# A change to a kernel

A Trainium2 kernel in Tile. Each change is traced through the code before it is run; then its result is given, and at the end why.

## The inputs

From the reference program:

~~~python
D_MODEL = 2048
BATCH = 1
SEQ = 256
DEPTH = 2
DEC_BATCH = 8
DEC_SEQ = 8
PAST_LEN = 2048
PAGE_SIZE = 128
N_MIXERS = 2
N_CONV_LAYERS = (DEPTH + 1) // 2
N_ATTN_LAYERS = DEPTH // 2
CONV_WIDTH = 31
CONV_STATE = CONV_WIDTH - 1
WINDOWS = (128, 512, 2048)
DILATIONS = (1, 4, 16)
N_GROUPS = 3
HEAD_DIM = 128
HEADS_PER_GROUP = D_MODEL // (2 * HEAD_DIM)
GROUP_WIDTH = HEADS_PER_GROUP * HEAD_DIM
QKV_WIDTH = N_GROUPS * 3 * GROUP_WIDTH
D_FF = 4 * D_MODEL
RMS_EPS = 1e-6
LN_EPS = 1e-5
NEG_INF = -1e30
SCALE = HEAD_DIM ** -0.5
kernel_name = "conformer_conv_dilated_swa_hybrid_step"
_first_inputs = setup_inputs
_narrow_inputs = setup_inputs
~~~

The reference program's inputs, by name, type and shape:

~~~text
x_prompt: float32 [1, 256, 2048]
x_sample: float32 [8, 8, 2048]
state_conv: float32 [1, 8, 30, 2048]
cache_kv_w128: float32 [1, 8, 128, 2, 8, 128]
cache_kv_w512: float32 [1, 8, 512, 2, 8, 128]
cache_kv_w2048: float32 [1, 8, 2048, 2, 8, 128]
norm_mix: float32 [2, 2048]
norm_mlp: float32 [2, 2048]
norm_final: float32 [2048]
conv_w_pw1: float32 [1, 2048, 4096]
conv_b_pw1: float32 [1, 4096]
conv_w_dw: float32 [1, 31, 2048]
conv_b_dw: float32 [1, 2048]
conv_ln_g: float32 [1, 2048]
conv_ln_b: float32 [1, 2048]
conv_w_pw2: float32 [1, 2048, 2048]
conv_b_pw2: float32 [1, 2048]
attn_w_qkv: float32 [1, 2048, 9216]
attn_w_o: float32 [1, 1024, 2048]
mlp_w1: float32 [2, 2048, 8192]
mlp_w2: float32 [2, 8192, 2048]
~~~

## The kernel

This version passes the check below. Parts that the changes do not touch are left out, as marked.

~~~python
from contextlib import ExitStack
import concourse.bass as bass
import concourse.tile as tile
from concourse import mybir
from concourse._compat import with_exitstack
import concourse._compat as _compat
def _warn_once_fixed(msg, *args, **kwargs):
    kwargs.pop("level", None)
    pass
_compat.warn_once_per_call_stack = _warn_once_fixed
_compat.log.warn_once_per_call_stack = _warn_once_fixed
try:
# ... lines 13 to 16 left out
F32 = mybir.dt.float32
# ... lines 18 to 20 left out
OP = mybir.AluOpType
AX = mybir.AxisListType
D = 2048
KB = D // 128
SEQ = 256
NB = 8
NS = 8
T = SEQ + NB * NS
H = 8
G = 3
CW = 31
HALO = CW - 1
SEG = HALO + 8
NSEG = T // 8
RMS_EPS = 1e-6
LN_EPS = 1e-5
NEG = -1e30
# ... lines 38 to 44 stand in the diff
V_MIX = (0, 16)
V_MLP = (32, 48)
V_FIN = 64
V_BPW1 = 80
V_BDW = 112
V_LNG = 128
V_LNB = 144
V_BPW2 = 160
V_N = 176
C_ID = 0
C_I2 = 128
C_SEL = 192
C_MN = 200
# ... lines 58 to 64 stand in the diff
def decoder_step(ctx: ExitStack, tc: tile.TileContext, I, O):
    nc = tc.nc
    pe, act, dve, pool, sp = nc.tensor, nc.scalar, nc.vector, nc.gpsimd, nc.sync
    consts = ctx.enter_context(tc.tile_pool(name="consts", bufs=1))
    rings = ctx.enter_context(tc.tile_pool(name="rings", bufs=3))
    small = ctx.enter_context(tc.tile_pool(name="small", bufs=2))
    big = ctx.enter_context(tc.tile_pool(name="big", bufs=1))
    tmps = [tc.tile_pool(name="tmp", bufs=2)]
    tmp = tmps[0].__enter__()
    psum = ctx.enter_context(tc.tile_pool(name="psum", bufs=3, space=bass.MemoryType.PSUM))
    x = consts.tile([128, KB, T], F32, name="x")
    vecs = consts.tile([128, V_N], F32, name="vecs")
    act.dma_start(vecs[:, :V_BPW1], I["vecs"][:, :V_BPW1])
    ones = consts.tile([128, 128], F32, name="ones")
    pool.memset(ones, 1.0)
    cst = consts.tile([128, C_N], F32, name="cst")
    ident = cst[:, C_ID:C_ID + 128]
# ... lines 82 to 85 left out
    def mm_tile():
        return psum.tile([128, 512], F32, name="mm", bufs=3)
    def s_tile():
        return psum.tile([128, 512], F32, name="s", bufs=3)
    def o_tile():
        return psum.tile([128, 1024], F32, name="o", bufs=1)
    def load(src, units=16):
        raw = rings.tile([128, 2048], F32, name="raw", bufs=4)
        sp.dma_start(raw[:, :units * 128], src)
        return raw
    def split(raw, u0, units):
        n = units * 128
        wh = rings.tile([128, 1024], F32R, name="wh", bufs=4)
        wl = rings.tile([128, 1024], F32R, name="wl", bufs=4)
        r = raw[:, u0 * 128:u0 * 128 + n]
        act.activation(wh[:, :n], r, AF.Copy)
        dve.tensor_sub(wl[:, :n], r, wh[:, :n])
        return wh, wl
    class Chunk:
        def __init__(self, src, units=16):
            self.raw, self.units, self.parts = load(src, units), units, {}
        def part(self, p):
# ... lines 108 to 110 left out
        def __getitem__(self, u):
            wh, wl = self.part(u // 8)
# ... lines 113 to 115 left out
        wh, wl = w
        pe.matmul(ps, wh, xh, start=start, stop=False)
        pe.matmul(ps, wh, xl, start=False, stop=False)
        pe.matmul(ps, wl, xh, start=False, stop=stop)
    def split_in(hi, lo, src, scale=None):
        if scale is None:
            act.activation(hi, src, AF.Copy)
            dve.tensor_sub(lo, src, hi)
        else:
            act.activation(hi, src, AF.Copy, scale=scale)
            dve.scalar_tensor_tensor(lo, src, scale, hi, op0=OP.mult, op1=OP.subtract)
    tiny = consts.tile([128, 2], F32, name="tiny")
    def rsqrt(out, v, after=None, temps=None):
        if after is not None:
            act.activation(tiny[:, 0:1], after, AF.Sqrt)
        s, y = temps or (tmp.tile([128, T], F32, name="q", bufs=2) for _ in range(2))
        act.activation(s, v, AF.Sqrt)
        if after is not None:
# ... lines 134 to 136 left out
        dve.scalar_tensor_tensor(s, s, -0.5, v, op0=OP.mult, op1=OP.mult)
        dve.scalar_tensor_tensor(out, s, 1.5, y, op0=OP.add, op1=OP.mult)
    def tokens(acc, n, eps):
        ps = s_tile()
        rs = small.tile([128, 4, 4], F32, name="rs", bufs=1)
        v, y, u, w = (rs[:, i, :3] for i in range(4))
        dve.memset(rs, 1.0)
        for i in range(3):
            m = min(128, T - 128 * i)
            pe.matmul(ps[:m, i:i + 1], acc[:, 128 * i:128 * i + m], ones[:, :1], start=True, stop=True)
        dve.tensor_scalar(rs[:, 0, :2], ps[:, :2], 1.0 / n, eps, op0=OP.mult, op1=OP.add)
        dve.tensor_scalar(rs[:64, 0, 2:3], ps[:64, 2:3], 1.0 / n, eps, op0=OP.mult, op1=OP.add)
# ... lines 149 to 151 left out
        dve.scalar_tensor_tensor(w, u, -0.5, v, op0=OP.mult, op1=OP.mult)
        dve.scalar_tensor_tensor(u, w, 1.5, y, op0=OP.add, op1=OP.mult)
        dg = tmp.tile([128, T], F32, name="q", bufs=2)
        for i in range(3):
            m = min(128, T - 128 * i)
            dve.tensor_scalar(dg[:m, 128 * i:128 * i + m], ident[:m, :m], u[:m, i:i + 1], None, op0=OP.mult)
        pr = s_tile()
        for i in range(3):
            m = min(128, T - 128 * i)
            pe.matmul(pr[:, 128 * i:128 * i + m], ones[:m], dg[:m, 128 * i:128 * i + m], start=True, stop=True)
        return pr[:, :T]
    class Norm:
        def __init__(self, gain):
            self.gain = gain
            self.acc = small.tile([128, T], F32, name="acc", bufs=1)
            self.n = 0
        def add(self, kb, sq=None, eng=dve):
            if self.n == 0:
                act.activation(self.acc, x[:, kb], AF.Square)
            else:
                if sq is None:
                    sq = tmp.tile([128, T], F32, name="sq", bufs=2)
                act.activation(sq, x[:, kb], AF.Square)
                eng.tensor_add(self.acc, self.acc, sq)
            self.n += 1
# ... lines 177 to 194 left out
    if True:
# ... lines 196 to 198 left out
        al = big.tile([128, KB, T], F32R, name="al")
# ... lines 200 to 218 left out
        with tc.tile_pool(name="conv", bufs=1) as conv:
# ... lines 220 to 226 left out
                    sts[q] = conv.tile([128, 4, NB * HALO], F32, name="st", bufs=2)
# ... lines 228 to 242 left out
            def glu_steps(f):
                box = {}
                def half(j, k):
                    def go():
                        if f == 0:
                            if k == 0:
                                box[j] = conv.tile([128, T], F32, name="pacc", bufs=4)
                                dve.tensor_mul(box[j], ps0[j], r0)
                            return
                        if f == 1 and k == 0:
                            box["w"] = w1[j]
                            box[j] = mm_tile()[:, :T]
                        elif k == 0:
                            box["w"] = Chunk(I["pw1"][2 * f + j])
                            box[j] = mm_tile()[:, :T]
                        for kt in range(8 * k, 8 * k + 8):
                            mm3(box[j], box["w"][kt], ah[:, kt], al[:, kt], kt == 0, kt == KB - 1)
# ... lines 260 to 285 left out
            def tap_steps(fs):
# ... lines 287 to 313 left out
                def tap(k):
                    def go():
                        n = max(0, n_pe - PE_FIRST)
                        pool_taps(k)
                        pe_taps(PE_FIRST + n * k // n_dve, PE_FIRST + n * (k + 1) // n_dve)
                        for f in fs:
                            a = seg(box[f][:, :T])
                            if k:
                                dve.scalar_tensor_tensor(a, win(f, k), dw(f, k), a, op0=OP.mult, op1=OP.add)
                            elif f < 2:
                                dve.tensor_scalar(a, win(f, k), dw(f, k), None, op0=OP.mult)
                            else:
                                dve.scalar_tensor_tensor(a, win(f, k), dw(f, k), seg(negm), op0=OP.mult, op1=OP.add)
                    return go
                def end():
                    for f in fs:
# ... lines 330 to 332 left out
                        if f == 0:
                            ps = s_tile()
                            pe.matmul(ps[:, :T], ones, d[:, 0], start=True, stop=True)
                            act.activation(negm, ps[:, :T], AF.Copy, scale=-1.0 / 128)
                        if f < 2:
                            dve.tensor_add(d[:, f], d[:, f], negm)
                        sq = tmp.tile([128, T], F32, name="sq", bufs=2)
                        act.activation(sq, d[:, f], AF.Square)
                        pe.matmul(stats[:, :T], ones, d[:, f], start=(f == 0), stop=(f == KB - 1))
                        pe.matmul(stats[:, 512:512 + T], ones, sq, start=(f == 0), stop=(f == KB - 1))
# ... lines 343 to 345 left out
            for fs in units + [None]:
                main = [g for f in fs for g in glu_steps(f)] if fs else []
                weave(main, prev)
                prev = (tap_steps(fs) if fs[0] < KB - 2 else tap_steps(fs[:1]) + tap_steps(fs[1:])) if fs else []
        e1 = small.tile([128, T], F32, name="acc", bufs=1)
        v = tmp.tile([128, T], F32, name="sg", bufs=2)
        t = tmp.tile([128, T], F32, name="sq", bufs=2)
        act.activation(e1, stats[:, :T], AF.Copy, scale=1.0 / D)
        dve.tensor_scalar(v, stats[:, 512:512 + T], 1.0 / D, LN_EPS, op0=OP.mult, op1=OP.add)
        dve.tensor_mul(t, e1, e1)
        dve.tensor_sub(v, v, t)
        rstd = small.tile([128, T], F32, name="r", bufs=1)
        rsqrt(rstd, v, gates[-1][:, :1])
        dve.tensor_mul(e1, e1, rstd)
        tb = big.tile([128, KB, T], F32, name="bl")
        ps4 = [mm_tile()[:, :T] for _ in range(3)] + [s_tile()[:, :T]]
        def pw2a(q):
            if q < 0:
                return
            w = Chunk(I["pw2a"][q])
            for j in range(4):
                kt = 4 * q + j
                for ob in range(4):
                    mm3(ps4[ob], w[4 * j + ob], ah[:, kt], al[:, kt], kt == 0, kt == KB - 1)
        for kb in range(KB):
# ... lines 371 to 373 left out
            sg = tmp.tile([128, T], F32, name=("sg", "q", "sq")[kb % 3], bufs=2)
# ... lines 375 to 379 left out
            split_in(ah[:, kb], al[:, kb], t)
        bh = big.tile([128, KB, T], F32R, name="bh")
        bl = big.tile([128, KB, T], F32R, name="bl")
        norm = Norm(V_MLP[0])
        def pw2_out(ob, ps):
            dve.scalar_tensor_tensor(x[:, ob], ps, vec(V_BPW2 + ob), x[:, ob], op0=OP.add, op1=OP.add)
            norm.split(ob, bh, bl)
            norm.add(ob)
        pw2a(3)
        for ob in range(4):
            pw2_out(ob, ps4[ob])
        for ob in range(4, KB):
            w = Chunk(I["pw2b"][ob - 4])
            ps = mm_tile()[:, :T]
            for kt in range(KB):
                mm3(ps, w[kt], ah[:, kt], al[:, kt], kt == 0, kt == KB - 1)
            pw2_out(ob, ps)
    def product(src, hi, lo):
        w = Chunk(src)
        ps = mm_tile()[:, :T]
# ... lines 400 to 402 left out
    def four(src, ps4, hi, lo, norm):
        for q in range(4):
            w = Chunk(src[q])
            for j in range(4):
# ... lines 407 to 409 left out
                for ob in range(4):
                    mm3(ps4[ob], w[4 * j + ob], hi[:, kt], lo[:, kt], kt == 0, kt == KB - 1)
    def mlp(layer, norm, done):
        hh = big.tile([128, KB, T], F32R, name="ah")
        hl = big.tile([128, KB, T], F32R, name="al")
        for hc in range(4):
            ps4 = []
            for ob in range(KB):
                if layer == 1 and hc == 0 and ob < 4:
                    if ob == 0:
                        ps4 = [t_()[:, :T] for t_ in (mm_tile, mm_tile, s_tile, s_tile)]
                        four(I["w1a_1"], ps4, bh, bl, norm)
                    ps = ps4[ob]
                else:
                    ps = product(I[f"w1_{layer}"][hc * KB + ob], bh, bl)
                if hc == 0 and ob == 0 and layer == 0:
                    norm.finish()
                t = tmp.tile([128, T], F32, name="sg", bufs=2)
                q = tmp.tile([128, T], F32, name="q", bufs=2)
                dve.scalar_tensor_tensor(t, ps, 0.0, norm.r, op0=OP.max, op1=OP.mult)
                act.activation(q, t, AF.Square)
                split_in(hh[:, ob], hl[:, ob], q)
            for ob in range(KB):
                ps = product(I[f"w2_{layer}"][hc, ob], hh, hl)
                dve.tensor_add(x[:, ob], x[:, ob], ps)
                if hc == 3:
                    done(ob)
    nxt = Norm(V_MIX[1])
    def done0(ob):
        nxt.split(ob, bh, bl)
        nxt.add(ob)
    mlp(0, norm, done0)
    norm = nxt
    tmps[0].__exit__(None, None, None)
    tmp = None
# ... lines 445 to 455 stand in the diff
        B = {}
        def diag(g, c):
            z = zz[:, g * 1024 + c:g * 1024 + c + 1]
            return bass.AP(tensor=z.tensor, offset=z.offset, ap=[list(z.ap[0]), [136, 8], [1, 8]])
        class Stream:
            AHEAD = 3
            def __init__(self):
                self.todo, self.later = [], []
            def add(self, pe_, post=None, chunk=None, part=0):
                self.todo.append((pe_, post, chunk, part))
            def run(self):
                halves = []
                for _, _, c, p in self.todo:
                    if c is not None and (c, p) not in halves:
                        halves.append((c, p))
                order = []
                for c, _ in halves:
                    if c not in order:
                        order.append(c)
                nload = nsplit = 0
                def loads(upto):
                    nonlocal nload
                    while nload < min(upto, len(order)):
                        order[nload].load()
                        nload += 1
                for pe_, post, c, p in self.todo:
                    need = halves.index((c, p)) if c is not None else nsplit - 1 - self.AHEAD
                    while nsplit < min(need + 1 + self.AHEAD, len(halves)):
                        k, q = halves[nsplit]
                        loads(order.index(k) + 1)
# ... lines 486 to 493 stand in the diff
                for f in self.later:
                    f()
        class Late:
            def __init__(self, src, units=16):
                self.src, self.units, self.parts, self.raw = src, units, {}, None
                self.parts_n = -(-units // 8)
            def load(self):
                self.raw = load(self.src, self.units)
            def part(self, p):
                if p not in self.parts:
                    self.parts[p] = split(self.raw, 8 * p, min(8, self.units - 8 * p))
                return self.parts[p]
            def __getitem__(self, u):
                wh, wl = self.part(u // 8)
                c = (u % 8) * 128
                return wh[:, c:c + 128], wl[:, c:c + 128]
        def softmax_tail(S, m, rows):
            l = small.tile([128, 1], F32, name="l")
# ... lines 512 to 523 stand in the diff
                    v = B[h, 2, g]
                    E["vt", g] = ps = s_tile()
                    for kb in range(2):
                        pe.transpose(ps[:, kb * 128:kb * 128 + 128], v[:, kb * 128:kb * 128 + 128], ident)
                    pe.transpose(ps[:64, 256:384], v[:, SEQ:], ident)
                def post():
# ... lines 530 to 542 stand in the diff
                        pe.matmul(ps[:64, g * 64:g * 64 + 64], B[h, 0, g][:, SEQ:], B[h, 1, g][:, SEQ:], start=True,
                                  stop=True)
                def post():
                    E["S"] = S = ap.tile([64, NKEY + NNEW], F32, name="S")
# ... lines 547 to 554 stand in the diff
                def go():
                    if i == 1:
                        both = o_tile()
                    for gs in gss:
                        E["ps", i, gs] = ps = s_tile() if i == 0 else both[:, 512 * (gs[0] // 2):512 * (gs[0] // 2) + 512]
                        for a, g in enumerate(gs):
                            pe.matmul(ps[:, a * n:a * n + n], B[h, 0, g][:, i * 128:i * 128 + 128], B[h, 1, g][:, :n],
                                      start=True, stop=True)
                def post():
                    if i == 0:
                        sp_ = ap.tile([128, 1536], F32, name="Sp")
                        E["Sp"], E["ptp"] = sp_[:, :768], sp_[:, 768:].rearrange("p (a b) -> p a b", b=128)
                    S = E["Sp"]
                    done = 0
                    for gs in gss:
                        w = len(gs) * n
                        dve.tensor_add(S[:, done:done + w], E["ps", i, gs][:, :w], cb[:, off + done:off + done + w])
                        done += w
# ... lines 573 to 588 stand in the diff
                    for c in range(3 * n):
                        g, kb = divmod(c, n)
                        pe.matmul(ps[:, :128], E["vn"][:, g, kb], E["ptp"][:, c], start=(c == 0), stop=(c == 3 * n - 1))
# ... lines 592 to 604 stand in the diff
                    done = last and (k == 2 or p == 1)
                    def go():
                        if first and p == 0:
                            E["qk"] = ps = s_tile()
                            pe.matmul(ps[:, :n], idb, cb[:, B_MS + c0:B_MS + c0 + n], start=True, stop=False)
                        ps = E["qk"]
                        wh, wl = c.part(p)
                        for j in range(nb):
                            pe.matmul(ps[:, :n], qpad[:, g, b0 + j], wh[:, j * n:j * n + n], start=False, stop=False)
                            pe.matmul(ps[:, :n], qpad[:, g, b0 + j], wl[:, j * n:j * n + n], start=False,
                                      stop=(done and j == nb - 1))
                        if done:
                            E["out", k] = ps
                    def post():
                        ps, S = E["out", k], E["S"]
# ... lines 620 to 638 stand in the diff
                        c = (t0 + t) * 128
                        pe.transpose(ps[:, t * 64:t * 64 + 64], E["S"][:, c:c + 128], ident[:64, :64])
                def post():
# ... lines 642 to 649 stand in the diff
                        c = NKEY + g * 64
                        pe.transpose(ps[:64, g * 64:g * 64 + 64], E["S"][:, c:c + 64], ident[:64, :64])
# ... lines 652 to 661 stand in the diff
                        E["o"] = o_tile()
# ... lines 663 to 677 stand in the diff
                    for g in range(G):
# ... lines 679 to 723 stand in the diff
                c = Late(I["qkv"][h, j])
                box = {}
                def quarter(q, c=c, j=j, box=box):
                    def go():
                        if q == 0:
                            box["ps"] = mm_tile()[:, :T]
# ... lines 730 to 746 stand in the diff
                    quarter(q)
            return L
        def wo_steps():
            L = []
            for j in range(8):
                c = Late(I["woa"][j], 2 * HA)
                for a in range(2):
                    for q in range(2):
                        def go(j=j, a=a, c=c, q=q):
                            if q == 0:
                                B["wo", j, a] = mm_tile()[:, :T]
                            for k in range(4 * q, min(4 * q + 4, HA)):
                                mm3(B["wo", j, a], c[a * HA + k], oh[:, k], ol[:, k], k == 0, k == HA - 1)
                        def post(j=j, a=a):
# ... lines 761 to 784 stand in the diff
            ps = mm_tile()[:, :T]
# ... lines 786 to 792 stand in the diff
    fin = []
    def done1(ob):
        if ob == 0:
            fin.append(big.tile([128, KB, T], F32, name="bh"))
        xg = fin[0]
        nxt.add(ob)
        act.activation(xg[:, ob], x[:, ob], AF.Copy, scale=vec(V_FIN + ob))
# ... lines 800 to 802 left out
    r1 = small.tile([128, T], F32, name="r", bufs=1)
    act.activation(r1, pr, AF.Copy)
    for q in range(8):
        s2 = slice(2 * q, 2 * q + 2)
        (pool if q in (3, 6) else dve).tensor_tensor(xg[:, s2], xg[:, s2], r1[:, None, :].to_broadcast([128, 2, T]),
                                                     op=OP.mult)
        (act if q % 2 else sp).dma_start(O["y"][:, s2], xg[:, s2])
def _masks():
    import numpy as np
    import ml_dtypes
    cst = np.zeros((128, C_N), np.float32)
    cst[:, C_ID:C_ID + 128] = np.eye(128)
    cst[:, C_I2:C_I2 + 64] = np.concatenate([np.eye(64), np.eye(64)])
# ... lines 816 to 822 stand in the diff
        for s in range(NS):
            p = 8 * b + s
            for g in range(G):
                for s2 in range(s + 1):
                    if (s - s2) % DILATIONS[g] == 0:
# ... lines 828 to 834 stand in the diff
                if (q - k) % DILATIONS[g] == 0 and q - k <= WINDOWS[g]:
                    mp[q // 128, q % 128, g, k] = 0
# ... lines 837 to 843 stand in the diff
def _layout(i):
    import numpy as np
    c = np.ascontiguousarray
    def cols(v):
        return v.reshape(-1, 128).T
    def tiles(w):
        k, n = w.shape
        return w.reshape(k // 128, 128, n // 128, 128).transpose(2, 1, 0, 3)
    a = {}
    xs = np.concatenate([i["x_prompt"].reshape(SEQ, D), i["x_sample"].reshape(NB * NS, D)])
    a["xT"] = c(xs.reshape(T, KB, 128).transpose(2, 1, 0))
    wdw = i["conv_w_dw"][0].reshape(CW, KB, 128).transpose(2, 1, 0).reshape(128, KB * CW)
    a["vecs"] = c(np.concatenate(
        [cols(i["norm_mix"][0]), cols(i["norm_mix"][1]), cols(i["norm_mlp"][0]), cols(i["norm_mlp"][1]),
         cols(i["norm_final"]), cols(i["conv_b_pw1"][0]), cols(i["conv_b_dw"][0]), cols(i["conv_ln_g"][0]),
         cols(i["conv_ln_b"][0]), cols(i["conv_b_pw2"][0])], axis=1))
    a["wdw"] = c(wdw)
    a["st"] = c(i["state_conv"][0].reshape(NB, HALO, KB, 128).transpose(3, 2, 0, 1).reshape(128, KB, NB * HALO))
    pw1 = tiles(i["conv_w_pw1"][0])
    a["pw1"] = c(pw1.reshape(2, KB, 128, KB, 128).transpose(1, 0, 2, 3, 4).reshape(2 * KB, 128, 2048))
    pw2 = tiles(i["conv_w_pw2"][0])
    a["pw2a"] = c(pw2[:4].reshape(4, 128, 4, 4, 128).transpose(2, 1, 3, 0, 4).reshape(4, 128, 2048))
    a["pw2b"] = c(pw2[4:].reshape(12, 128, 2048))
    for n in range(2):
        w1 = tiles(i["mlp_w1"][n])
        a[f"w1_{n}"] = c(w1.reshape(64, 128, 2048))
# ... lines 870 to 877 stand in the diff
    k0 = i["cache_kv_w128"][0][:, :, 0]
    a["k0"] = c(k0.transpose(2, 3, 0, 1).reshape(H, 128, 1024))
# ... lines 880 to 893 stand in the diff
def kernel(**inputs):
    import numpy as np
# ... lines 896 to 902 stand in the diff
        decoder_step(tc, I, O)
    r = _run(nc, [arrays], core_ids=[0]).results[0]
    c = np.ascontiguousarray
    y = r["out_y"].transpose(2, 1, 0).reshape(T, D)
    cp = c(r["out_cp"].transpose(2, 1, 0).reshape(1, 1, HALO, D))
    cs = c(r["out_cs"].reshape(128, KB, NB, HALO).transpose(2, 3, 1, 0).reshape(1, NB, HALO, D))
    kv = r["out_kv"].transpose(2, 4, 1, 0, 3)
    out = [c(y[:SEQ].reshape(1, SEQ, D)), c(y[SEQ:].reshape(NB, NS, D)), cp, cs]
    for g in range(G):
        keep = min(WINDOWS[g], SEQ)
        out.append(c(kv[g, SEQ - keep:SEQ].reshape(1, 1, keep, 2, H, 128)))
        out.append(c(kv[g, SEQ:].reshape(1, NB, NS, 2, H, 128)))
    return tuple(out)
~~~

## The check

Each version is built for the chip and then run in the instruction-level simulator with its race detector on. The run must end, and the outputs must be finite and agree with the reference within bounds. A version can fail by a data race, a semaphore race, a deadlock, NaN or inf, wrong values, a read of memory that it has not written, or a refusal by the build. The simulator fills memory that was never written with NaN and refuses most reads of bytes that still belong to an earlier tile. Tile gives a tile its slot at its first write; tiles of one tag take their slots in the order in which the code first writes them, while other ready work may be reordered; a deadlock over slots is found when the kernel is built. The race detector takes semaphore waits and drains, with what follows from them, as order. Queue order serves between TensorE's matmuls and transposes, except in the row-tile case below; on another engine it does not order a compute instruction's write after an earlier compute instruction's read, whatever the distance. It also counts as data races, when nothing orders them, two engines on one PSUM bank and 32-partition quadrant, reads included; two matmuls from different row tiles of one tiling mode into one bank and quadrant; and two Pool instructions in which different Q7 cores both read or both write the same 16 partitions, the cores being counted from each operand's start partition. A wait on an engine's compute instruction covers its earlier compute instructions. Most reads of SBUF or PSUM bytes last written under another tensor's name are refused, padding included.

## Change 1, to the kernel above

~~~diff
--- before.py
+++ after.py
@@ -38,7 +38,9 @@
 SCALE = 128 ** -0.5
 WINDOWS = (128, 512, 2048)
 DILATIONS = (1, 4, 16)
-NKEY = 1664
+QKV_ORDER = ((0, 2), (2, 0), (2, 1), (2, 2), (1, 0), (1, 1), (1, 2), (0, 0), (0, 1))
+NKEY = 768
+NPE = 640
 NNEW = 192
 HA = 7
 PE_FIRST = 2
@@ -58,7 +60,7 @@
 C_N = C_MN + NNEW
 B_ID = 0
 B_MS = 128
-B_MP = B_MS + NKEY
+B_MP = B_MS + NPE
 B_N = B_MP + 1152
 CV_TAPS = {14: (11, 12), 15: (11, 12)}
 @with_exitstack
@@ -445,11 +447,12 @@
     with tc.tile_pool(name="attn", bufs=1) as ap:
         oo = big.tile([128, 2, H, T], F32R, name="ah")
         oh, ol = oo[:, 0], oo[:, 1]
-        zz = big.tile([128, 3 * 1024 + 13 * 128], F32R, name="al")
-        qpad = zz[:, :3072].rearrange("p (g b c) -> p g b c", g=3, b=NB)
-        pt = zz[:, 3072:].rearrange("p (t c) -> p t c", t=13)
-        dve.tensor_scalar(zz[:, :3072].rearrange("p (a b) -> p a b", b=128),
-                          ones[:, None, :].to_broadcast([128, 24, 128]), 0.0, None, op0=OP.mult)
+        zz = ap.tile([128, 2 * 1024 + 5 * 128], F32R, name="zz")
+        qpad = zz[:, :2048].rearrange("p (g b c) -> p g b c", g=2, b=NB)
+        pt = zz[:, 2048:].rearrange("p (t c) -> p t c", t=5)
+        dve.tensor_scalar(zz[:, :2048].rearrange("p (a b) -> p a b", b=128),
+                          ones[:, None, :].to_broadcast([128, 16, 128]), 0.0, None, op0=OP.mult)
+        spread = big.tile([128, 5, 1024], F32, name="al")
         cb = ap.tile([128, B_N], BF, name="cb")
         pool.dma_start(cb, I["cb"])
         idb = cb[:, B_ID:B_ID + 128]
@@ -486,8 +489,10 @@
                         k.part(q)
                         loads(order.index(k) + (5 if q == k.parts_n - 1 else 4))
                         nsplit += 1
-                    if pe_ is not None:
-                        pe_()
+                    if pe_ is None:
+                        post()
+                        continue
+                    pe_()
                     last, self.later = self.later, ([post] if post is not None else [])
                     for f in last:
                         f()
@@ -512,12 +517,51 @@
             act.activation(S, S, AF.Exp, bias=m[:rows], accum_out=l[:rows])
             dve.reciprocal(l[:rows], l[:rows])
             dve.tensor_scalar(S, S, l[:rows], None, op0=OP.mult)
-        def side(h):
+        todo = []
+        def add(pos, pe_, post=None, chunk=None, part=0):
+            todo.append((pos, len(todo), (pe_, post, chunk, part)))
+        E2 = {}
+        slots = [0]
+        def piece(kind, h, b, at):
+            n = slots[0]
+            slots[0] += 1
+            t = spread[:, n % 4]
+            def fetch():
+                sp.dma_start(t, I[kind + "2"][h, b])
+            def mult():
+                wide = spread[:, 4]
+                pool.partition_broadcast(wide, E2[kind, h, b // 4][32 * (b % 4):32 * (b % 4) + 1, :])
+                pool.tensor_mul(t, t, wide)
+            def total():
+                if b == 0:
+                    E2["sum", kind, h] = ap.tile([128, NB * NS], F32, name="t" + kind, bufs=2)
+                dve.tensor_reduce(E2["sum", kind, h][:, 8 * b:8 * b + 8], t.rearrange("p (a c) -> p a c", a=8),
+                                  axis=AX.X, op=OP.add)
+            add(at - 2.9, None, fetch)
+            add(at, None, mult)
+            add(at + 4, None, total)
+        def row(kind, h, half, src):
+            r = E2[kind, h, half] = ap.tile([128, 1024], F32, name="R", bufs=2)
+            for j in range(4):
+                b = 4 * half + j
+                sp.dma_start(r[32 * j:32 * j + 1, :], src[8 * b:8 * b + 8, :])
+        def scores2(h, t0):
+            def go():
+                E2["qT", h] = ps = s_tile()
+                pe.transpose(ps[:64, :128], B[h, 0, 2][:, SEQ:], ident)
+            def post():
+                q = ap.tile([64, 128], F32, name="qT")
+                act.activation(q, E2["qT", h][:64, :128], AF.Copy)
+                for half in range(2):
+                    row("k", h, half, q)
+            add(t0 + 6, go, post)
+            for b in range(NB):
+                piece("k", h, b, t0 + 8.2 + 1.75 * b)
+        def side(h, t0):
             E = {}
-            L = []
-            def step(w, pe_, post=None, chunk=None, part=0):
-                L.append((w, (pe_, post, chunk, part)))
-            def v_t(g):
+            def step(pos, pe_, post=None, chunk=None, part=0):
+                add(t0 + pos, pe_, post, chunk, part)
+            def v_t(pos, g):
                 def go():
                     if g == 0:
                         E["vn"] = ap.tile([128, 3, 3, 128], F32, name="vn")
@@ -530,13 +574,13 @@
                     ps, vn = E["vt", g], E["vn"]
                     act.activation(vn[:, g, 0:2], ps[:, :256].rearrange("p (a b) -> p a b", a=2), AF.Copy)
                     act.activation(vn[:64, g, 2], ps[:64, 256:384], AF.Copy)
-                step(.3, go, post)
+                step(pos, go, post)
             def q_fill():
-                for g in range(G):
+                for g in range(2):
                     q = B[h, 0, g][:, SEQ:].rearrange("p (b s) -> p b s", b=NB)
                     act.activation(diag(g, 0), q, AF.Copy)
                     dve.tensor_sub(diag(g, 64), q, diag(g, 0))
-            def new_s():
+            def new_s(pos):
                 def go():
                     E["new"] = ps = s_tile()
                     for g in range(G):
@@ -547,8 +591,16 @@
                     E["m"] = small.tile([64, 8], F32, name="m")
                     dve.tensor_add(S[:, NKEY:], E["new"][:64, :NNEW], cst[:64, C_MN:C_MN + NNEW])
                     dve.tensor_reduce(E["m"][:, 0:1], S[:, NKEY:], axis=AX.X, op=OP.max)
-                step(.3, go, post)
-            def p_s(i):
+                step(pos, go, post)
+            def scores2_in(pos):
+                def go():
+                    E["s2"] = ps = s_tile()
+                    pe.transpose(ps[:64, :128], E2["sum", "k", h], ident)
+                def post():
+                    act.activation(E["S"][:, NPE:NKEY], E["s2"][:64, :128], AF.Copy)
+                    dve.tensor_reduce(E["m"][:, 3:4], E["s2"][:64, :128], axis=AX.X, op=OP.max)
+                step(pos, go, post)
+            def p_s(pos, i):
                 n = 128 * (i + 1)
                 off = B_MP + (0 if i == 0 else 384)
                 gss = ((0, 1, 2),) if i == 0 else ((0, 1), (2,))
@@ -573,16 +625,16 @@
                     m = small.tile([128, 1], F32, name="mx")
                     dve.tensor_reduce(m, S[:, :3 * n], axis=AX.X, op=OP.max, negate=True)
                     softmax_tail(S[:, :3 * n], m, 128)
-                step(.3, go, post)
-            def p_t(i, c0):
+                step(pos, go, post)
+            def p_t(pos, i, c0):
                 def go():
                     E["pt", i, c0] = ps = s_tile()
                     for c in range(3):
                         pe.transpose(ps[:, c * 128:c * 128 + 128], E["Sp"][:, (c0 + c) * 128:(c0 + c + 1) * 128], ident)
                 def post():
                     act.activation(E["ptp"][:, c0:c0 + 3], E["pt", i, c0][:, :384].rearrange("p (a b) -> p a b", a=3), AF.Copy)
-                step(.3, go, post)
-            def p_o(i):
+                step(pos, go, post)
+            def p_o(pos, i):
                 n = i + 1
                 def go():
                     E["po"] = ps = s_tile()
@@ -592,13 +644,13 @@
                 def post():
                     cs = slice(i * 128, i * 128 + 128)
                     split_in(oh[:, h, cs], ol[:, h, cs], E["po"][:, :128])
-                step(.3, go, post)
-            C0 = {0: (0, 512), 2: (512, 128), 3: (640, 512), 5: (1152, 512)}
-            def qk(k):
-                c = Late(I["k0"][h], 8) if k == 2 else Late(I["k1"][h, k] if k < 2 else I["k2"][h, k - 3])
-                first, last = k in C0, k in (1, 2, 4, 6)
-                c0, n = C0[k if first else k - 1]
-                g = (1, 1, 0, 2, 2, 2, 2)[k]
+                step(pos, go, post)
+            C0 = {0: (0, 512), 2: (512, 128)}
+            def qk(k, *pos):
+                c = Late(I["k0"][h], 8) if k == 2 else Late(I["k1"][h, k])
+                first, last = k in C0, k in (1, 2)
+                c0, n = C0[k if first else 0]
+                g = (1, 1, 0)[k]
                 nb = 8 if k == 2 else 2
                 def half(p):
                     b0 = 0 if k == 2 else (0 if first else 4) + 2 * p
@@ -620,19 +672,14 @@
                         act.activation(S[:, c0:c0 + n], ps[:64, :n], AF.Copy)
                         dve.tensor_add(S[:, c0:c0 + n], ps[64:128, :n], S[:, c0:c0 + n])
                         dve.tensor_reduce(E["m"][:, k:k + 1], S[:, c0:c0 + n], axis=AX.X, op=OP.max)
-                    step(1.25, go, post if done else None, c, p)
+                    step(pos[p], go, post if done else None, c, p)
                 for p in range(c.parts_n):
                     half(p)
             def s_soft():
-                m = E["m"]
                 n = small.tile([64, 1], F32, name="mn")
-                dve.tensor_max(m[:, 3:4], m[:, 0:1], m[:, 1:2])
-                dve.tensor_max(m[:, 5:6], m[:, 2:3], m[:, 4:5])
-                dve.tensor_max(m[:, 7:8], m[:, 6:7], m[:, 3:4])
-                dve.tensor_max(m[:, 0:1], m[:, 7:8], m[:, 5:6])
-                dve.tensor_scalar(n, m[:, 0:1], -1.0, None, op0=OP.mult)
+                dve.tensor_reduce(n, E["m"][:, 0:4], axis=AX.X, op=OP.max, negate=True)
                 softmax_tail(E["S"], n, 64)
-            def s_t(t0, n):
+            def s_t(pos, t0, n):
                 def go():
                     E["st", t0] = ps = s_tile()
                     for t in range(n):
@@ -642,8 +689,8 @@
                     pv = E["st", t0][:, :n * 64].rearrange("p (t c) -> p t c", t=n)
                     act.activation(pt[:, t0:t0 + n, 0:64], pv, AF.Copy)
                     dve.tensor_sub(pt[:, t0:t0 + n, 64:128], pv, pt[:, t0:t0 + n, 0:64])
-                step(.3, go, post)
-            def n_t():
+                step(pos, go, post)
+            def n_t(pos):
                 def go():
                     E["nt"] = ps = s_tile()
                     for g in range(G):
@@ -652,10 +699,10 @@
                 def post():
                     E["pn"] = pn = ap.tile([64, NNEW], F32, name="pn")
                     act.activation(pn, E["nt"][:64, :NNEW], AF.Copy)
-                step(.3, go, post)
-            def pv(t):
+                step(pos, go, post)
+            def pv(pos, t):
                 if t % 2 == 0:
-                    E["v", t // 2] = Late(I["v"][h, t // 2]) if t < 12 else Late(I["v6"][h], 8)
+                    E["v", t // 2] = Late(I["v"][h, t // 2]) if t < 4 else Late(I["v0"][h], 8)
                 c = E["v", t // 2]
                 def go():
                     if t == 0:
@@ -663,15 +710,15 @@
                     for wi, w in enumerate(c.part(t % 2)):
                         for a in range(2):
                             pe.matmul(E["o"][:, a * 512:a * 512 + 512], pt[:, t], w[:, a * 512:a * 512 + 512],
-                                      start=(t == 0 and wi == 0), stop=(t == 12 and wi == 1))
-                step(1.25, go, None, c, t % 2)
+                                      start=(t == 0 and wi == 0), stop=(t == 4 and wi == 1))
+                step(pos, go, None, c, t % 2)
             def s_red():
                 om = ap.tile([128, NB, 128], F32, name="Sp")
                 E["orr"] = ap.tile([128, 128], F32, name="orr")
                 dve.tensor_tensor(om, E["o"].rearrange("p (b d) -> p b d", b=NB),
                                   sel[:, :, None].to_broadcast([128, NB, 128]), op=OP.mult)
                 dve.tensor_reduce(E["orr"], om.rearrange("p b d -> p d b"), axis=AX.X, op=OP.add)
-            def s_out():
+            def s_out(pos):
                 def go():
                     E["so"] = ps = s_tile()
                     pe.matmul(ps[:, :64], E["orr"], i2, start=True, stop=False)
@@ -679,45 +726,44 @@
                         pe.matmul(ps[:, :64], E["vn"][:64, g, 2], E["pn"][:, g * 64:g * 64 + 64], start=False,
                                   stop=(g == G - 1))
                 def post():
-                    split_in(oh[:, h, SEQ:], ol[:, h, SEQ:], E["so"][:, :64])
-                step(.3, go, post)
+                    E["os"] = ap.tile([128, 64], F32, name="os")
+                    dve.tensor_copy(E["os"], E["so"][:, :64])
+                    if last:
+                        s_end()
+                step(pos, go, post)
+            def s_end():
+                dve.tensor_add(E["os"], E["os"], E2["sum", "v", h])
+                split_in(oh[:, h, SEQ:], ol[:, h, SEQ:], E["os"])
+            last = h == H - 1
             for g in range(G):
-                v_t(g)
-            step(0, None, q_fill)
-            new_s()
-            p_s(0)
-            qk(0)
-            p_t(0, 0)
-            qk_late = len(L)
-            qk(1)
-            L.insert(qk_late + 1, None)
-            p_o_at = qk_late + 1
-            n0 = len(L)
-            p_o(0)
-            L[p_o_at] = L.pop()
-            p_s(1)
-            qk(2)
-            qk(3)
-            p_t(1, 0)
-            p_t(1, 3)
-            qk(4)
-            p_o(1)
-            qk(5)
-            qk(6)
-            step(2, None, None)
-            step(1, None, s_soft)
-            step(5, None, None)
-            s_t(0, 8)
-            s_t(8, 5)
-            n_t()
-            step(1.5, None, None)
-            for t in range(13):
-                pv(t)
-            step(.5, None, None)
-            step(4 if h < H - 1 else 6, None, s_red)
-            s_out()
-            step(0, None, None)
-            return L
+                v_t(.3 * g, g)
+            step(.9, None, q_fill)
+            new_s(1)
+            scores2_in(1.3)
+            p_s(1.6, 0)
+            qk(0, 2.5, 3.5)
+            qk(1, 4.6, 5.6)
+            p_t(5, 0, 0)
+            qk(2, 6.6)
+            p_o(7.2, 0)
+            p_s(8.2, 1)
+            step(8.8, None, s_soft)
+            p_t(12.3, 1, 0)
+            p_t(12.6, 1, 3)
+            s_t(13, 0, 5)
+            n_t(13.3)
+            p_o(15.5, 1)
+            t2 = 12.2 if last else 22.4
+            step(t2 - 3, None, lambda: row("v", h, 0, E["S"][:, NPE:NKEY]))
+            step(t2 - 3 if last else t2 - .5, None, lambda: row("v", h, 1, E["S"][:, NPE:NKEY]))
+            for b in range(NB):
+                piece("v", h, b, t0 + t2 + (2 if last else 1.75) * b)
+            for t in range(5):
+                pv(17 + 2.2 * t, t)
+            step(28, None, s_red)
+            s_out(31.5)
+            if not last:
+                step(38.8, None, s_end)
         def qkv_steps(h):
             L = []
             for j in range(9):
@@ -730,17 +776,17 @@
                         for kt in range(4 * q, 4 * q + 4):
                             mm3(box["ps"], c[kt], bh[:, kt], bl[:, kt], kt == 0, kt == KB - 1)
                     def post():
-                        r, g = 2 - j // 3, j % 3
+                        r, g = QKV_ORDER[j]
                         ps = box["ps"]
                         if h == 0 and j == 0:
                             w3 = ap.tile([128, 3, T], F32, name="Sp")
                             norm.finish([w3[:, i] for i in range(3)])
-                        t = ap.tile([128, T], F32, name=f"{'qkv'[r]}{g}")
+                        t = ap.tile([128, T], F32, name=f"{'qkv'[r]}{g}", bufs=2 if j == 0 else 1)
                         if r == 0:
                             dve.scalar_tensor_tensor(t, ps, SCALE, norm.r, op0=OP.mult, op1=OP.mult)
                         else:
                             dve.tensor_mul(t, ps, norm.r)
-                            pool.dma_start(O["kv"][h, r - 1, g], t)
+                            sp.dma_start(O["kv"][h, r - 1, g], t)
                         B[h, r, g] = t
                     L.append((go, post if q == 3 else None, c, q // 2))
                 for q in range(4):
@@ -761,24 +807,19 @@
                             ob = 2 * j + a
                             dve.tensor_add(x[:, ob], x[:, ob], B["wo", j, a])
                         L.append((go, post if q else None, c, (a * HA + (6 if q else 3)) // 8))
-            return L
-        def merge(main, L):
-            total = sum(w for w, _ in L) or 1
-            i, done = 0, 0.0
-            for w, st_ in L:
-                S.add(*st_)
-                done += w
-                while i < len(main) and i < done / total * len(main):
-                    S.add(*main[i])
-                    i += 1
-            for m in main[i:]:
-                S.add(*m)
+            return L[0:5:2] + L[1:6:2] + L[6:]
         norm2 = Norm(V_MLP[1])
         with tc.manual_schedule():
+            for h in range(H + 1):
+                for i, st in enumerate(qkv_steps(h) if h < H else wo_steps()):
+                    add(36 * h + i, *st)
+                if h < H:
+                    scores2(h, 36 * h)
+                if h:
+                    side(h - 1, 36 * h)
             S = Stream()
-            for h in range(H):
-                merge(qkv_steps(h), side(h - 1) if h else [])
-            merge(wo_steps(), side(H - 1))
+            for _, _, st in sorted(todo, key=lambda e: e[:2]):
+                S.add(*st)
             S.run()
         w = Chunk(I["wob"])
         for ob in range(KB):
@@ -786,7 +827,7 @@
             mm3(ps, w[ob], oh[:, HA], ol[:, HA], True, True)
             dve.tensor_add(x[:, ob], x[:, ob], ps)
             norm2.split(ob, bh, bl)
-            norm2.add(ob, ap.tile([128, T], F32, name=f"q{ob % 3}"), pool)
+            norm2.add(ob, ap.tile([128, T], F32, name=f"k{ob % 3}"), pool)
         norm = norm2
     nxt = Norm(V_FIN)
     tmp = ctx.enter_context(tc.tile_pool(name="tmp2", bufs=2))
@@ -816,7 +857,7 @@
     for p in range(128):
         cst[p, C_SEL + p % 64 // 8] = 1.0
     mn = np.full((64, G, 64), NEG, np.float32)
-    ms = np.full((128, NKEY), NEG, np.float32)
+    ms = np.full((128, NPE), NEG, np.float32)
     ms[64:] = 0
     mp = np.full((2, 128, G, 256), NEG, np.float32)
     for b in range(NB):
@@ -828,7 +869,6 @@
                         mn[p, g, 8 * b + s2] = 0
             ms[p, [r for r in range(512) if r % 4 == s % 4 and r >= s]] = 0
             ms[p, [512 + r for r in range(128) if r >= s]] = 0
-            ms[p, 640 + 128 * s:768 + 128 * s] = 0
     for q in range(256):
         for g in range(G):
             for k in range(q + 1):
@@ -837,7 +877,7 @@
     cst[:64, C_MN:] = mn.reshape(64, NNEW)
     cb = np.zeros((128, B_N), np.float32)
     cb[:64, B_ID:B_ID + 64] = np.eye(64)
-    cb[:, B_MS:B_MS + NKEY] = ms
+    cb[:, B_MS:B_MS + NPE] = ms
     cb[:, B_MP:B_MP + 384] = mp[0][:, :, :128].reshape(128, 384)
     cb[:, B_MP + 384:] = mp[1].reshape(128, 768)
     return cst, cb.astype(ml_dtypes.bfloat16)
@@ -870,8 +910,9 @@
         if n == 1:
             a["w1a_1"] = c(w1[:4].reshape(4, 128, 4, 4, 128).transpose(2, 1, 3, 0, 4).reshape(4, 128, 2048))
         a[f"w2_{n}"] = c(i["mlp_w2"][n].reshape(4, KB, 128, KB, 128).transpose(0, 3, 2, 1, 4).reshape(4, KB, 128, 2048))
-    w = i["attn_w_qkv"][0].reshape(KB, 128, G, 3, H, 128)[:, :, :, ::-1]
-    a["qkv"] = c(w.transpose(4, 3, 2, 1, 0, 5).reshape(H, 9, 128, 2048))
+    w = i["attn_w_qkv"][0].reshape(KB, 128, G, 3, H, 128)
+    a["qkv"] = c(w.transpose(4, 2, 3, 1, 0, 5)[:, [g for _, g in QKV_ORDER], [r for r, _ in QKV_ORDER]]
+                 .reshape(H, 9, 128, 2048))
     w = i["attn_w_o"][0].reshape(H, 128, KB, 128)
     a["woa"] = c(w[:HA].reshape(HA, 128, 8, 2, 128).transpose(2, 1, 3, 0, 4).reshape(8, 128, 2 * HA * 128))
     a["wob"] = c(w[HA].reshape(128, 2048))
@@ -880,14 +921,12 @@
     k1 = i["cache_kv_w512"][0][:, :, 0].reshape(2, 4, 512, H, 128)
     a["k1"] = c(k1.transpose(3, 0, 4, 1, 2).reshape(H, 2, 128, 2048))
     c2 = i["cache_kv_w2048"][0].reshape(NB, 128, 16, 2, H, 128)[:, :, :NS]
-    k2 = c2[:, :, :, 0].reshape(2, 4, 128, 2, 4, H, 128)
-    a["k2"] = c(k2.transpose(5, 3, 0, 6, 1, 4, 2).reshape(H, 4, 128, 2048))
+    a["k2"] = c(c2[:, :, :, 0].transpose(3, 0, 1, 2, 4).reshape(H, NB, 128, 1024))
+    a["v2"] = c(c2[:, :, :, 1].transpose(3, 0, 4, 2, 1).reshape(H, NB, 128, 1024))
     v1 = i["cache_kv_w512"][0][:, :, 1].reshape(NB, 4, 128, H, 128).transpose(3, 1, 2, 0, 4)
     v0 = i["cache_kv_w128"][0][:, :, 1].reshape(NB, 1, 128, H, 128).transpose(3, 1, 2, 0, 4)
-    v2 = c2[:, :, :, 1].transpose(3, 2, 1, 0, 4)
-    v = np.concatenate([v1, v0, v2], axis=1)
-    a["v"] = c(v[:, :12].reshape(H, 6, 2, 128, 1024).transpose(0, 1, 3, 2, 4).reshape(H, 6, 128, 2048))
-    a["v6"] = c(v[:, 12].reshape(H, 128, 1024))
+    a["v"] = c(v1.reshape(H, 2, 2, 128, 1024).transpose(0, 1, 3, 2, 4).reshape(H, 2, 128, 2048))
+    a["v0"] = c(v0.reshape(H, 128, 1024))
     a["cst"], a["cb"] = _masks()
     return a
 _OUT = {"y": (128, KB, T), "cp": (128, KB, HALO), "cs": (128, KB, NB * HALO), "kv": (H, 2, G, 128, T)}
@@ -896,7 +935,7 @@
     import concourse.bacc as _bacc
     from concourse.bass_utils import run_bass_kernel_spmd as _run
     arrays = _layout({k: np.asarray(v) for k, v in inputs.items()})
-    nc = _bacc.Bacc("TRN2", target_bir_lowering=False, num_devices=1)
+    nc = _bacc.Bacc("TRN2", target_bir_lowering=False, num_devices=1, dynamic_dma_scratch_size=2048)
     I = {k: nc.dram_tensor(k, v.shape, mybir.dt.from_np(v.dtype), kind="ExternalInput").ap() for k, v in arrays.items()}
     O = {k: nc.dram_tensor("out_" + k, s, F32, kind="ExternalOutput").ap() for k, s in _OUT.items()}
     with tile.TileContext(nc) as tc:
~~~

### Trace

1. Hunks in order.
 - Constants: `NKEY` 1664→768, new `NPE = 640`, new `QKV_ORDER`; `B_MP` follows `NPE`.
 - Attention head: `zz` moves to pool `ap` with 2 groups and 5 key tiles; the slot `al` becomes `spread` [128, 5, 1024].
 - `Stream.run`: an entry without PE work runs its `post` at once.
 - New `piece`, `row`, `scores2`; tags `R` (2), `tk`/`tv` (2), `qT`, `os`; Pool broadcasts and multiplies.
 - `side` places steps by position; `qk` and `pv` lose group 2; `s_soft` takes four maxima.
 - `qkv_steps`: new order, `q2` gets 2 buffers, KV stores move to SP.
 - `wo_steps` returns `L[0:5:2] + L[1:6:2] + L[6:]`; `merge` becomes a sort.
 - `norm2.add` uses tags `k0..k2`; masks and layouts follow; the DMA scratch is 2048.

2. Are the group 2 values right? `k2` is [H, NB, key, s·d]. `row` puts `src[8*b:8*b+8, :]`, 8×128, into one row at partition 32j. The broadcast puts that row on 128 partitions, the product is reduced over d, and `sum` is [key, 64]. `scores2_in` transposes it to [64, 128] in columns 640..767. `v2` is [d, s·key], reduced over key to [d, 64], which `s_end` adds to `os`. The removed mask line had freed the whole block of token s, so no mask is missed. The layout closes this.

3. Are `m[:, 0:4]` all written before `s_soft`? Column 0 comes from `new_s`, 1 from qk(1), 2 from qk(2) at 6.6, 3 from `scores2_in`. A PE step's post is emitted after the next PE step. Before 8.8 the only post pending is that of `p_s(1)` at 8.2, which does not touch `m`. All four columns are in.

4. `spread` slots: piece n fetches at `at - 2.9`, multiplies at `at`, totals at `at + 4`. Piece n+4 fetches at `at + 7 - 2.9 = at + 4.1`, after the total. From k (last 20.45) to v (first 22.4) the gap is 1.95. `wide` is one slice that only Pool writes and reads, and Tile adds its waits. No late read is found.

5. Tag `R`: k halves at 36h+6, used up to 13.45 and 20.45; v halves at 19.4 and 21.9, used up to 27.65 and 34.65; the next k rows come at 42. For the last head both rows are at 9.2, after head 6's uses end at 286.65. `q2` with two buffers covers `p_s(1)` at 8.2 reading the old q while the new one is written at about 3. `v0` is rewritten after 7, past `v_t`. These orders hold.

6. Space: `zz` 10752, `R` 8192, `q2` 1280, sums 1024, `qT` 512 and `os` 256 are added, 22016 bytes. `cb` falls by 2048 and `S` by 3584, and the smaller scratch may return 14336. Growth is about 2 KiB; the total cannot be formed from the printed lines.

7. Pool: `partition_broadcast` reads one row at partition 32j and writes 128 partitions; `tensor_mul` reads and writes from partition 0. Only the broadcast reads `R`, and Tile's waits on `wide` order it with the multiplies. Operands are in SBUF, which GpSimd may access.

8. Reordered `wo_steps`, t0 = 288. L0 = (j0,a0,q0), L1 = (j0,a0,q1), L2 = (j0,a1,q0), L3 = (j0,a1,q1), L4 = (j1,a0,q0), L5 = (j1,a0,q1). Positions: 288 L0, 289 L2, 290 L4, 291 L1, 292 L3, 293 L5. The aim is that `s_end` of head 6, at 252+38.8 = 290.8, precedes the first read of `oh[:, 6]` at 291, and it does. Accumulators: three `mm` tiles are open and there are 3 buffers. The fourth, at 294, follows L1's post. PSUM closes.

9. What of the weight halves? `wh` and `wl` have `bufs=4` and `AHEAD = 3`. By first use the halves are a = (c0,0), a+1 = (c0,1), a+2 = (c1,0), a+3 = qk(0) part 0 (290.5), a+4 = qk(0) part 1 (291.5). At 288 the loop `while nsplit < min(need + 1 + self.AHEAD, ...)` splits up to a+3. At 289, need = a+1, so a+4 is split. Its `wh` is the fifth, taking the slot of half a. L1 at 291 still reads half a: `c[a * HA + k]` for k = 4..6 are units 4..6, part 0, the cached tile. So the split of a+4 must wait for the PE's matmuls at 291.

10. Is such a late read harmless? In the kernel before the change, L2 reads unit 7 (part 0) just after a+4's split is emitted. There ACT waits for a matmul with nothing between that needs ACT. That shows one late read can be tolerated, not the longer span here.

11. Does the PE need ACT or DVE before it finishes 291? After the split at 289, ACT receives the post of `v_t(2)` (288.6), because its post is emitted after the PE work at 289. The `s` tiles number 3: `v_t` 0, 1, 2, then `new_s`, `scores2_in`, and `p_s(0)` at 289.6. That last one takes the slot of `v_t(2)`, which that ACT copy releases. So PE at 289.6 waits for an ACT copy behind the split, and the split waits for PE at 291.

12. A second loop: L1 at 291 reads `oh[:, 6]` written by `s_end` at 290.8. Its `split_in` begins with an ACT activation emitted after a+4's split; its DVE part stands behind a+4's `wl` subtraction, which waits on half a's `wl`. ACT and DVE queues are FIFO per the Trainium skill's PSUM page, so a blocked head holds what follows.

13. Could the order be changed? If other ready ACT work may pass the blocked split, the copies go first, 291 runs and a+4 follows before 291.5; a+5 and a+6 also find slots freed at 292 and 293. The code sits under `tc.manual_schedule()`, which suggests the written order is kept. Its exact rule is not printed.

14. Weighing: values, `R`, `spread` and PSUM counts close. The one fault met is the slot cycle of steps 9 to 12, which stands if the written order is kept on ACT and DVE. It would be found at build time, before any value is computed. The forecast is a deadlock over `wh`/`wl` slots at the start of the output projection, with a pass left open if work is reordered.

Verdict before the run: it deadlocks (chance of passing: 40 in 100).

### Result

The version deadlocked.

~~~text
DeadlockException: Deadlock detected!
Tile raw_19442 (needed by I-19443, InstDMACopy from kernel.py::96) is waiting for a slot of tag 'raw' (without tag= or offset=, a tile's tag is its name) of pool 'rings' (bufs=4); all of that tag's slots are held by raw_19169, raw_19247, raw_19292, raw_19375.
Tile wh_19481 (needed by I-19483, InstActivation from kernel.py::103) is waiting for a slot of tag 'wh' (without tag= or offset=, a tile's tag is its name) of pool 'rings' (bufs=4); all of that tag's slots are held by wh_19331, wh_19371, wh_19407, wh_19438.
Tile s_19512 (needed by I-19513, InstMatmult from kernel.py::613) is waiting for a slot of tag 's' (without tag= or offset=, a tile's tag is its name) of pool 'psum' (bufs=3); all of that tag's slots are held by s_19470, s_19502, s_19506.
If the tiles on a line above must be live at the same time, raise bufs= for their tag or give some of them another tag.
  line 941, in kernel: with tile.TileContext(nc) as tc:
~~~

## Trying a fix

Steps 9 and 11 found it: wh_19481 is half a+4, and s_19512 (line 613) is p_s(0)'s tile; raw_19442 is held up likewise. The cure restores wo order, so each half is released sooner, and supplies head 6's sum before position 289 by advancing `total` and `s_end`.

~~~diff
--- before.py
+++ after.py
@@ -540,5 +540,5 @@
             add(at - 2.9, None, fetch)
             add(at, None, mult)
-            add(at + 4, None, total)
+            add(at + 2, None, total)
         def row(kind, h, half, src):
             r = E2[kind, h, half] = ap.tile([128, 1024], F32, name="R", bufs=2)
@@ -764,5 +764,5 @@
             s_out(31.5)
             if not last:
-                step(38.8, None, s_end)
+                step(36.8, None, s_end)
         def qkv_steps(h):
             L = []
@@ -808,5 +808,5 @@
                             dve.tensor_add(x[:, ob], x[:, ob], B["wo", j, a])
                         L.append((go, post if q else None, c, (a * HA + (6 if q else 3)) // 8))
-            return L[0:5:2] + L[1:6:2] + L[6:]
+            return L
         norm2 = Norm(V_MLP[1])
         with tc.manual_schedule():
~~~

Half a is last read at 290, by the step whose loop emits a+4's split; a+8's split at 292.6 waits for 294, with no PE need behind it. Head 6's last total falls at 288.65 and `s_end` at 288.8, before `oh[:, 6]` is read at 289. No space is added. Earlier totals may hold DVE behind Pool, without a cycle in the recount. Numerical or race faults hidden by the build stop remain the main risk. Chance of passing: 72 in 100.

The patched version passed the check.

The run confirms three lines taken together, none tested alone; the patched version was not run on a chip. They cure the fault. Given up are the reordered start and two positions between Pool's multiply and `total`. More `wh`/`wl` buffers, untried, would cost space. "each half is released sooner" is false: (c1,0) still ends at 294. "a+8's split at 292.6 waits for 294" is false: any slot serves, and `qk(1)` part 0 frees one at 292.6.

## Why change 1 failed

The rule, from the message: a tile waits for a slot while all `bufs` slots of its tag are held, and any of them will do. At 289 the first of the four halves to end is `qk(0)` part 0, at 290.5, behind `p_s(0)`.

Before the change, `merge` put no `wo` step that needs a second half ahead of `p_s(0)`. In the patched version L1 at 289 needs only half a, and the fifth split comes at 290.

On a chip. The build stops while the instructions are being ordered, so no program exists and nothing reaches a chip.

The trace in hindsight. Steps 9 and 11 decided it, with the right tags and the right ACT copy.
- Step 9, "taking the slot of half a", and step 11, "waits for PE at 291": the message wants any of four slots, and `qk(0)` part 0 ends at 290.5. The cycle stands, since 290.5 also lies behind `p_s(0)`.
- Step 12's loop rested on half a's slot for a+4's split. A slot freed at 290.5 comes before L1 at 291, so a+4's split closes no loop through `s_end`. The next split does: a+5's, emitted at 290, needs a second slot. After 290.5 the next to free is half a's at 291, where L1 waits for the ACT work of `s_end` at 290.8, queued behind that split. So moving `p_s(0)` alone would not have been enough; the patch also places `s_end` at 288.8, ahead of L1 and of both splits.

Step 13's doubt is settled: the written order held on ACT. Step 13's "freed at 292 and 293" is off: unit 7 of (c1,0) is still read by L6 at 294, so that half does not end at 293. Step 10 is wrong about the earlier kernel: its `merge` weights put `qk(0)` part 0, L1 and `qk(0)` part 1 between a+4's split and L2, so the split just before L2's read of unit 7 is a later one. The space sum, which step 6 left open, passes in the patched version.

To carry over. When steps that share split weight halves are reordered under a manual schedule, list for each look-ahead split which of the ring's slots is freed first, and check that the engine freeing it needs nothing queued behind that split.
